# A change to a kernel

A Trainium2 kernel in Tile. Each change is traced through the code before it is run; then its result is given, and at the end why.

## The inputs

From the reference program:

~~~python
D_MODEL = 1024
BATCH = 1
SEQ = 1024
DEPTH = 2
GRID_W = 64
CTX_LEN = 256
EPS = 1e-6
N_MOD = 6
RET_HEADS = 4
RET_DK = 128
RET_DV = 128
RET_CHUNK = 128
ROPE_BASE = 10000.0
FNET_GROUPS = 4
FNET_CH = 128
DN_HEADS = 4
DN_DK = 128
DN_DV = 128
DN_CHUNK = 64
DN_CONV = 3
SGU_GROUPS = 4
SGU_CH = 128
SGU_CHUNK = 128
MOE_GROUPS = 4
MOE_EXP_PER_GROUP = 8
MOE_EXPERTS = MOE_GROUPS * MOE_EXP_PER_GROUP
MOE_TOP_K = 2
MOE_HIDDEN = 512
MOE_BLOCK = 128
RET_QK = RET_HEADS * RET_DK
RET_V = RET_HEADS * RET_DV
FNET_W = FNET_GROUPS * FNET_CH
E_K = RET_QK
E_V = 2 * RET_QK
E_G = 2 * RET_QK + RET_V
E_F = 2 * RET_QK + 2 * RET_V
EVEN_IN = E_F + FNET_W
EVEN_MIX = RET_V + FNET_W
DN_QK = DN_HEADS * DN_DK
DN_V = DN_HEADS * DN_DV
SGU_W = SGU_GROUPS * SGU_CH
O_K = DN_QK
O_V = 2 * DN_QK
O_Z = 2 * DN_QK + DN_V
O_A = O_Z + DN_V
O_U = O_A + 4 * DN_HEADS
O_S = O_U + SGU_W
ODD_IN = O_S + SGU_W
ODD_MIX = DN_V + SGU_W
kernel_name = 'hybrid_prefix_diffusion_block'
F32 = jnp.float32
~~~

The reference program's inputs, by name, type and shape:

~~~text
x: float32 [1, 1024, 1024]
c: float32 [1, 1024]
ctx: float32 [1, 256, 1024]
c_ctx: float32 [1024]
norm1_w: float32 [2, 1024]
norm2_w: float32 [2, 1024]
ada_w: float32 [2, 1024, 6144]
ada_b: float32 [2, 6144]
even_w_in: float32 [1, 1024, 2560]
ret_decay_logit: float32 [1, 2, 4]
ret_gn_w: float32 [1, 512]
even_w_out: float32 [1, 1024, 1024]
odd_w_in: float32 [1, 1024, 3088]
dn_conv_w: float32 [1, 3, 1536]
dn_a_log: float32 [1, 2, 4]
dn_dt_bias: float32 [1, 2, 4]
dn_norm_w: float32 [1, 128]
sgu_w: float32 [1, 4, 128, 128]
sgu_b: float32 [1, 4, 128]
odd_w_out: float32 [1, 1024, 1024]
router_g_w: float32 [2, 1024, 4]
router_g_b: float32 [2, 4]
router_e_w: float32 [2, 1024, 32]
router_e_b: float32 [2, 32]
moe_w_gate: float32 [2, 32, 1024, 512]
moe_w_up: float32 [2, 32, 1024, 512]
moe_w_down: float32 [2, 32, 512, 1024]
final_norm_w: float32 [1024]
~~~

## The kernel

This version passes the check below. Parts that the changes do not touch are left out, as marked.

~~~python
import math
from contextlib import ExitStack
import numpy as np
import concourse.bass as bass
import concourse.tile as tile
from concourse import mybir
F32 = mybir.dt.float32
F32R = mybir.dt.float32r
BF16 = mybir.dt.bfloat16
F16 = mybir.dt.float16
I32 = mybir.dt.int32
AF = mybir.ActivationFunctionType
OP = mybir.AluOpType
AX = mybir.AxisListType
PSUM = bass.MemoryType.PSUM
DRAM = bass.MemoryType.DRAM
P = 128
D = 1024
KD = D // P
# ... lines 20 to 29 left out
OUTW, SLOTS, DMAM, POOLQ, THIRD = 0, ("x", "c0", "cy", "kx1", "R32"), 0, 0, 1
# ... lines 31 to 76 left out
class InOrder:
    def __init__(self, core, name, engine, keep):
        self.core, self.name, self.engine, self.keep, self.last = core, name, engine, keep, None
    def __getattr__(self, op):
        def call(*a, **k):
            r = getattr(self.engine, op)(*a, **k)
            if self.keep:
                if self.last is not None:
                    self.core.emit.after(r, self.last)
                self.last = r
            self.core.note(self.name, op, a, k)
            if LOG is not None:
# ... lines 89 to 91 left out
class Ordered:
    PLAIN = (AF.Copy, AF.Identity, AF.Square)
    def __init__(self, emit, nc):
        self.emit = emit
        names = ("tensor", "vector", "scalar", "gpsimd", "sync")
        for i, n in enumerate(names):
            setattr(self, n, InOrder(self, n, getattr(nc, n), i < 3))
        self.t = dict.fromkeys(names, 0.0)
        self.done, self.used, self.slots, self.bufs = {}, {}, {}, {}
        self.end, self.dma, self.table = 0.0, 0.0, None
    def cost(self, eng, op, out, ins, func):
# ... lines 103 to 110 left out
        if eng == "scalar":
            c = 0.02 + n / 1060
            if func is not None and func not in self.PLAIN and func != self.table:
# ... lines 114 to 117 left out
    def free(self, tag, m):
        for key, l in self.slots.items():
            if key.startswith(tag + "_"):
# ... lines 121 to 123 left out
    def note(self, eng, op, a, k):
# ... lines 125 to 129 left out
        acc = k.get("accum_out")
        ins = [x for x in aps if x is not out and x is not acc]
# ... lines 132 to 134 left out
        if out.space != DRAM and out.name not in self.done:
# ... lines 136 to 140 left out
            l.append(out.name)
        start = max(self.t[eng], ready) if eng != "gpsimd" or POOLQ else ready
        free = self.t[eng]
# ... lines 144 to 156 left out
        if acc is not None:
# ... lines 158 to 162 left out
        self.gen, self.prio, self.low, self.when, self.n, self.at, self.over = gen, prio, low, when, 0, 0.0, False
        self.slots = ()
class Weave:
    def __init__(self, core):
        self.core, self.live = core, []
    def start(self, gen, prio, low=False, when=None, after=None):
        x = Part(gen, prio, low, when)
        if after is not None:
            x.at = self.core.done[after.name]
        self.live.append(x)
        self.live.sort(key=lambda x: x.prio)
        return x
    def step(self, x):
# ... lines 176 to 178 left out
        x.at, x.slots = self.core.end, ()
        if y is self:
# ... lines 181 to 184 left out
        elif y is not None:
# ... lines 186 to 189 left out
    def able(self, x):
        return x.when is None or x.when()
# ... lines 192 to 212 left out
    def finish(self, *xs):
        self.until(lambda: all(x.over for x in xs))
# ... lines 215 to 220 left out
class Emit:
# ... lines 222 to 234 left out
    def rsqrt_steps(self, pool, x, n, name, scale=1.0, eps=EPS):
        v = self.nc.vector
        xe = pool.tile([P, n], F32, name=name + "_x", tag=name + "_x")
        xh = pool.tile([P, n], F32, name=name + "_h", tag=name + "_h")
        y = pool.tile([P, n], F32, name=name + "_y", tag=name + "_y")
        s = xe
        v.tensor_scalar(out=xe, in0=x, scalar1=scale, scalar2=eps, op0=OP.mult, op1=OP.add)
        yield
        v.tensor_scalar(out=xh, in0=xe, scalar1=-0.5, scalar2=None, op0=OP.mult)
        v.tensor_scalar(out=s.bitcast(I32), in0=xe.bitcast(I32), scalar1=1, scalar2=None, op0=OP.logical_shift_right)
# ... lines 245 to 247 left out
        for _ in range(3):
            v.tensor_tensor(out=s, in0=y, in1=y, op=OP.mult)
            yield
            v.tensor_tensor(out=s, in0=s, in1=xh, op=OP.mult)
            yield
            v.scalar_tensor_tensor(out=y, in0=s, scalar=1.5, in1=y, op0=OP.add, op1=OP.mult)
            yield
        return y
    def after(self, inst, other):
        self.tc.add_manual_dep(inst.ins, other.ins.name, mybir.DependencyInfo(mybir.DependencyClass.NoSync, mybir.DependencyReason.DATA), reason="order")
    def split(self, pool, raw, shape, name, after=None):
        hi = pool.tile(shape, F32R, name=name + "h", tag=name + "h")
        lo = pool.tile(shape, F32R, name=name + "l", tag=name + "l")
        a = self.nc.scalar.activation(hi, raw, AF.Copy)
        b = self.nc.vector.tensor_tensor(out=lo, in0=raw, in1=hi.bitcast(F32), op=OP.subtract)
        if after:
            self.after(a, after[0])
            self.after(b, after[1])
# ... lines 266 to 277 stand in the diff
            self.cst = st.enter_context(tc.tile_pool(name="cst", bufs=1))
            self.dr = st.enter_context(tc.tile_pool(name="dr", bufs=1, space=DRAM))
            self.rt = st.enter_context(tc.tile_pool(name="rt", bufs=1))
            self.consts()
            self.ada_setup()
            self.xs = [self.t["ctx"][0, 0:128], self.t["ctx"][0, 128:256]] + [self.t["x"][0, i * 128:(i + 1) * 128] for i in range(8)]
            self.rawn = 2112
            self.tags = {"op": ("op", 2), "lg": ("lg", 1)}
            with tc.tile_pool(name="raw", bufs=4, reuse_waits="tile") as self.raw:
                self.layer0_a()
                if upto <= 1:
                    return
                self.layer0_b()
                if upto <= 2:
                    self.nc.sync.dma_start(self.dbg["x1"], self.x1_d)
                    self.nc.sync.dma_start(self.dbg["h2"], self.h2_d)
                    self.nc.sync.dma_start(self.dbg["lgt"], self.lgt)
                    return
# ... lines 296 to 301 left out
    def consts(self):
# ... lines 303 to 307 left out
        self.one = self.cst.tile([P, 1], F32, name="one1")
        nc.vector.memset(self.one, 1.0)
# ... lines 310 to 323 left out
    def ada_begin(self, c):
# ... lines 325 to 330 left out
        nc.scalar.activation(self.cs[:, :, 0:2], cc.rearrange("p a k -> p k a"), AF.Silu)
    def ada_steps(self, layer, blk, pool, ps):
        nc, t = self.nc, self.t
        box = {}
        def step(k):
            w = self.raw.tile([P, self.rawn], F32, name="raw", tag="raw")[:, 0:2048]
# ... lines 337 to 357 left out
            S, A, nw = [(self.Sc, self.Ac, self.n1c), (self.S2c, None, None), (None, self.A2c, self.n2c)][blk]
            for i in range(2):
                if S is not None:
                    nc.vector.tensor_copy(col(S[:, layer, i]), tv[:, :, 2 * blk:2 * blk + 2, i])
                if A is not None:
                    j = 2 if blk == 0 else 0
                    nc.vector.scalar_tensor_tensor(out=col(A[:, layer, i]), in0=tv[:, :, j:j + 2, i], scalar=1.0, in1=col(nw[:, layer]), op0=OP.add, op1=OP.mult)
# ... lines 365 to 369 left out
    def bcast(self, pool, src, name, bufs=None):
# ... lines 371 to 399 left out
    def modulate(self, layer, i, hT, xt):
# ... lines 401 to 403 left out
        hi, lo = [h[:, :, o:o + P] for h in hT[b]]
# ... lines 405 to 407 left out
        nc.scalar.activation(hi, xt, AF.Copy)
        nc.vector.tensor_tensor(out=lo, in0=xt, in1=hi.bitcast(F32), op=OP.subtract)
    def hT_pool(self, st, name):
        hp = st.enter_context(self.tc.tile_pool(name=name, bufs=1, reuse_waits="tile"))
        return [tuple(hp.tile([P, KD, n], F32R, name=f"{name}{x}{b}") for x in "hl") for b, (t0, n) in enumerate(BLKS)]
    def wpiece(self, pool, W, c0, n=2):
        nc = self.nc
        raw = self.raw.tile([P, self.rawn], F32, name="raw", tag="raw")[:, 0:KD * n * P].rearrange("p (k c) -> p k c", k=KD)
# ... lines 416 to 418 left out
    def layer0_a(self):
# ... lines 420 to 427 left out
        pool = lambda s, **k: s.enter_context(tc.tile_pool(reuse_waits="tile", **k))
        with ExitStack() as st:
            self.hst = ExitStack()
            h01 = pool(self.hst, name="hT", bufs=1)
            self.ada_begin(pool(st, name="ada", bufs=1))
            h2 = pool(st, name="hT2", bufs=1)
            hT = [tuple((h2 if b == 2 else h01).tile([P, KD, n], F32R, name=f"hT{x}{b}") for x in "hl") for b, (t0, n) in enumerate(BLKS)]
# ... lines 435 to 437 left out
            wsp = pool(st, name="w", bufs=3)
            sg = pool(st, name="sg", bufs=2)
            ps = pool(st, name="ips", bufs=1, space=PSUM)
            bg = []
            with ExitStack() as s2:
# ... lines 443 to 450 left out
                def wv_half(h):
                    raw = self.raw.tile([P, self.rawn], F32, name="raw", tag="raw")[:, 0:2048].rearrange("p (k c) -> p k c", k=KD)
                    nc.sync.dma_start(raw, W[:, 1024 + h * 256:1280 + h * 256].rearrange("(k p) c -> p k c", p=P))
                    c = slice(h * 256, h * 256 + 256)
# ... lines 455 to 457 left out
                for i, f in enumerate(self.ada_steps(0, 0, sg, ps)):
# ... lines 459 to 463 left out
                self.modulate(0, 0, hT, xt.pop(0))
                wv_half(1)
                xt[2] = self.norm_T(wk, ps, xload(2))
                self.modulate(0, 1, hT, xt.pop(1))
                for blk in ((0, 1), (0, 2), (1, 0), (1, 1), (1, 2)):
                    bg += self.ada_steps(*blk, sg, ps)
                for i in range(10):
                    if i + 3 < 10:
                        xt[i + 3] = self.norm_T(wk, ps, xload(i + 3))
                    if i + 2 < 10:
                        self.modulate(0, i + 2, hT, xt.pop(i + 2))
                    b, o = self.place(i)
                    acc = ps.tile([P, 512], F32, name="acc", tag="acc", bufs=4)
                    for c in (slice(0, 256), slice(256, 512)) if i == 0 else (slice(0, 512),):
                        for k in range(KD):
                            self.mm3(acc[:, c], hT[b][0][:, k, o:o + P], hT[b][1][:, k, o:o + P], wvh[:, k, c], wvl[:, k, c], k == 0, k == KD - 1)
# ... lines 480 to 482 left out
                    if i >= 5:
                        bg.pop(0)()
            self.inproj0(st, hT, W, wsp, sg, ps, bg, pool)
    def inproj0(self, st, hT, W, wsp, sg, ps, bg, pool):
        tc, nc, t = self.tc, self.nc, self.t
        rp = pool(st, name="rp", bufs=1)
        fst = ExitStack()
# ... lines 490 to 500 left out
        for g in range(4):
            ch_todo.setdefault(g + 1, []).append(lambda g=g: ch_todo.setdefault(g + 2, []).insert(0, self.fnet(g, ft[g], fp, ps, chcs, tok, tokc)))
# ... lines 503 to 507 left out
        for u, (s, b) in enumerate(units):
# ... lines 509 to 524 left out
            acc = ps.tile([P, 512], F32, name="acc", tag="acc", bufs=4)
            for k in range(KD):
                self.mm3(acc[:, 0:n], wh[:, k, :], wl[:, k, :], hT[b][0][:, k, :], hT[b][1][:, k, :], k == 0, k == KD - 1)
# ... lines 528 to 531 left out
            if bg and (b or s % 2):
                bg.pop(0)()
            if ret:
                ret.pop(0)()
            if s == 15 and b < 2:
                drain(self.load_wout(None, t["even_w_out"][0], self.wsc, [(1,), (0, 3)][b], self.wo_at))
            if b == 2:
                for f in ch_todo.pop(s, []):
# ... lines 540 to 542 left out
    def evac0(self, what, ch, b, t0, n, acc, sg, rope):
# ... lines 544 to 553 left out
        else:
            nc.scalar.activation(e[:, 0:n], acc[:, 0:n], AF.Silu if what == "g" else AF.Copy)
        nc.gpsimd.dma_start(dst[ch * P:(ch + 1) * P, t0:t0 + n], e[:, 0:n])
    def fnet(self, g, ft, fp, ps, chcs, tok, tokc):
# ... lines 558 to 571 left out
        A, S = OP.add, OP.subtract
        c = float(np.sqrt(np.float64(0.5)))
        re, im = slice(0, 128), slice(128, 256)
        tt(out=Y[:, 0:4], in0=X[:, 0:4], in1=X[:, 4:8], op=A)
        tt(out=Y[:, 4:8], in0=X[:, 0:4], in1=X[:, 4:8], op=S)
        Z = fp.tile([P, 8, 256], F32, name="fx", tag="fx")
        tt(out=Z[:, 0:2], in0=Y[:, 0:2], in1=Y[:, 2:4], op=A)
        tt(out=Z[:, 2:4], in0=Y[:, 0:2], in1=Y[:, 2:4], op=S)
        tt(out=Z[:, 4, re], in0=Y[:, 4, re], in1=Y[:, 6, im], op=A)
        tt(out=Z[:, 4, im], in0=Y[:, 4, im], in1=Y[:, 6, re], op=S)
        tt(out=Z[:, 6, re], in0=Y[:, 4, re], in1=Y[:, 6, im], op=S)
        tt(out=Z[:, 6, im], in0=Y[:, 4, im], in1=Y[:, 6, re], op=A)
        M = ac
        tt(out=M[:, 0], in0=Y[:, 5], in1=Y[:, 7], op=S)
        tt(out=M[:, 1], in0=Y[:, 5], in1=Y[:, 7], op=A)
        tt(out=Z[:, 5, re], in0=M[:, 0, re], in1=M[:, 1, im], op=A)
        tt(out=Z[:, 5, im], in0=M[:, 0, im], in1=M[:, 1, re], op=S)
        tt(out=Z[:, 7, re], in0=M[:, 1, re], in1=M[:, 0, im], op=A)
        tt(out=Z[:, 7, im], in0=M[:, 1, im], in1=M[:, 0, re], op=S)
        G = fp.tile([P, 8, 256], F32, name="fx", tag="fx")
        tt(out=G[:, 0], in0=Z[:, 0], in1=Z[:, 1], op=A)
        tt(out=G[:, 4], in0=Z[:, 0], in1=Z[:, 1], op=S)
        tt(out=G[:, 2, re], in0=Z[:, 2, re], in1=Z[:, 3, im], op=A)
        tt(out=G[:, 2, im], in0=Z[:, 2, im], in1=Z[:, 3, re], op=S)
        tt(out=G[:, 6, re], in0=Z[:, 2, re], in1=Z[:, 3, im], op=S)
        tt(out=G[:, 6, im], in0=Z[:, 2, im], in1=Z[:, 3, re], op=A)
        stt = v.scalar_tensor_tensor
        stt(out=G[:, 1], in0=Z[:, 5], scalar=c, in1=Z[:, 4], op0=OP.mult, op1=A)
        stt(out=G[:, 5], in0=Z[:, 5], scalar=-c, in1=Z[:, 4], op0=OP.mult, op1=A)
        stt(out=G[:, 3, re], in0=Z[:, 7, im], scalar=c, in1=Z[:, 6, re], op0=OP.mult, op1=A)
        stt(out=G[:, 3, im], in0=Z[:, 7, re], scalar=-c, in1=Z[:, 6, im], op0=OP.mult, op1=A)
        stt(out=G[:, 7, re], in0=Z[:, 7, im], scalar=-c, in1=Z[:, 6, re], op0=OP.mult, op1=A)
        stt(out=G[:, 7, im], in0=Z[:, 7, re], scalar=c, in1=Z[:, 6, im], op0=OP.mult, op1=A)
# ... lines 605 to 649 left out
    def ret_begin(self, ps):
        tc, nc = self.tc, self.nc
        self.b0 = ExitStack()
        b0 = self.b0.enter_context(tc.tile_pool(name="b0", bufs=1, side="right", reuse_waits="tile"))
# ... lines 654 to 656 left out
        wk = self.wk0 = self.b0.enter_context(tc.tile_pool(name="wk0", bufs=2, side="right", reuse_waits="tile"))
        order = [1, 0] + list(range(9, 1, -1))
        st = [None]
        def step(j):
# ... lines 661 to 664 left out
            self.ret_step(new, st[0], kv, 1)
            nc.gpsimd.dma_start(self.SB_d[nn], new.rearrange("p h c -> p (h c)"))
            st[0] = new
# ... lines 668 to 684 left out
    def ret_step(self, new, old, kv, d):
        if old is None:
# ... lines 687 to 690 left out
    def layer0_b(self):
        tc, nc, t = self.tc, self.nc, self.t
        pool = lambda s, **k: s.enter_context(tc.tile_pool(reuse_waits="tile", **k))
        with ExitStack() as st:
            b1 = pool(st, name="b1", bufs=1)
            wk = pool(st, name="wk", bufs=2)
            ps = pool(st, name="bps", bufs=1, space=PSUM)
            self.SF = None
            m, o = {}, {}
            for s in range(12):
# ... lines 701 to 705 left out
                if 0 < s < 11:
                    drain(self.out_rows(0, wk, 1 if s < 3 else 0))
                    x = self.outproj(0, wk, ps, s - 1, *m.pop(s - 1))
                    drain(self.out_norm(0, wk, s - 1, x))
                    o[s - 1] = x
                if s > 1:
                    drain(self.router(0, wk, ps, s - 2, o.pop(s - 2), s - 2, 1 if s < 4 else 0))
# ... lines 713 to 716 left out
    def load_wout(self, pool, W, scales, qs=(1, 0, 3, 2), at={}):
        nc = self.nc
        for q in qs:
            nh, kh = divmod(q, 2)
            raw = self.raw.tile([P, self.rawn], F32, name="raw", tag="raw")[:, 0:2048].rearrange("p (k c) -> p k c", k=4)
            nc.sync.dma_start(raw, W[kh * 512:(kh + 1) * 512, nh * 512:(nh + 1) * 512].rearrange("(k p) c -> p k c", p=P))
            yield raw,
            hi, lo = at.get(q) or [pool.tile([P, 4, 512], F32R, name=f"wo{x}{q}") for x in "hl"]
            self.wo[nh, kh] = (hi, lo)
            if scales[kh * 4] is None:
                nc.scalar.activation(hi, raw, AF.Copy)
                yield
                nc.vector.tensor_tensor(out=lo, in0=raw, in1=hi.bitcast(F32), op=OP.subtract)
                yield
            else:
                for k in range(4):
                    s = scales[kh * 4 + k]
                    nc.scalar.activation(hi[:, k], raw[:, k], AF.Copy, scale=s)
                    yield
                    nc.vector.scalar_tensor_tensor(out=lo[:, k], in0=raw[:, k], scalar=s, in1=hi[:, k].bitcast(F32), op0=OP.mult, op1=OP.subtract)
# ... lines 737 to 751 left out
    def ret_chunk(self, wk, ps, n):
# ... lines 753 to 761 left out
        for d, S in ((0, SF), (1, SB)):
            if S is not None:
# ... lines 764 to 770 left out
        for h in range(4):
            l = [(qd[:, d, h, :], S[:, h, :]) for d, S in ((0, SF), (1, SB)) if S is not None] + [(sm[:, h, :], vv[:, h, :])]
            for i, (a, b) in enumerate(l):
# ... lines 774 to 811 left out
    def outproj(self, layer, wk, ps, n, mh, ml, between=lambda: None):
# ... lines 813 to 816 left out
        for nh in range(2):
            op = ps.tile([P, 512], F32, name="op", tag=self.tags["op"][0], bufs=self.tags["op"][1])
            for i, k in enumerate((4, 5, 6, 7, 0, 1, 2, 3)):
                wh, wl = self.wo[nh, k // 4]
                self.mm3(op, mh[:, k, :], ml[:, k, :], wh[:, k % 4, :], wl[:, k % 4, :], i == 0, i == KD - 1, between)
            c = slice(nh * 512, nh * 512 + 512)
# ... lines 823 to 840 left out
    def router(self, layer, wk, ps, i, x, n, which):
# ... lines 842 to 854 left out
        xT = wk.tile([P, KD, P], F32, name="h2T", tag="h2T", bufs=1)
        for half in range(2):
# ... lines 857 to 859 left out
            nc.scalar.activation(xT[:, half * 4:half * 4 + 4], tp, AF.Copy)
# ... lines 861 to 863 left out
        for k in range(KD):
            nc.tensor.matmul(lg, lhsT=xT[:, k, :], rhs=self.wra[:, k, :], start=(k == 0), stop=(k == KD - 1))
        v.scalar_tensor_tensor(out=self.lgt[:, i, :], in0=lg, scalar=self.rn.pop(n), in1=self.rk, op0=OP.mult, op1=OP.add)
    def chunk_T(self, pool, src, n, tag, bufs=None):
# ... lines 868 to 870 left out
    def flat(self, pool, src, tag, bufs=None):
# ... lines 872 to 874 left out
    def route_begin(self, layer, t0):
        nc, t = self.nc, self.t
        rt = self.rt
        NT = 10 - t0
        f = lambda n, *sh, dt=F32: rt.tile([P, *sh], dt, name=n, tag=n)
        self.lgt, self.tokg, self.key, self.gx8 = f("lgt", NT, 36), f("tokg", NT, 2, 2), f("key", 2, NT), f("rank", 2, NT)
        self.lsum, self.crun, self.cnt = f("lsum", 64), f("crun", 32), f("cnt", 32)
        self.sidx, self.gidx, self.desc = f("sidx", 32, dt=I32), f("gidx", 32, dt=I32), f("desc", 8)
# ... lines 883 to 888 left out
    def route_part(self, ps, a, n, tag):
# ... lines 890 to 892 left out
        NT = self.lgt.shape[1]
        last = a + n == NT
        tl = slice(a, a + n)
        scr = self.raw.tile([P, self.rawn], F32, name="raw", tag="raw")
        at = [0]
# ... lines 898 to 914 left out
        def first_max(x, k, ds):
# ... lines 916 to 918 left out
            tt(out=e, in0=e, in1=bc(ds[:, None, :], n, k), op=OP.mult)
            red(out=r, in_=e, op=OP.max, axis=AX.X)
            tt(out=o, in0=bc(ds[:, None, :], n, k), in1=bc(r[:, :, None], n, k), op=OP.is_equal)
# ... lines 922 to 936 left out
        for o in (o1, o2):
            f = sm(n, 4, 8)
            tt(out=f, in0=bc(og[:, :, :, None], n, 4, 8), in1=bc(o[:, :, None, :], n, 4, 8), op=OP.mult)
            oh.append(f.rearrange("p n g e -> p n (g e)"))
# ... lines 941 to 955 left out
        if last:
# ... lines 957 to 962 left out
        Bs = [sm(P) for _ in range(2 if n == 1 else 3)]
# ... lines 964 to 972 left out
        def add(col):
            c = slice(col, col + 32)
            if a == 0:
                v.tensor_copy(self.lsum[:, c], ls[:, c])
            else:
                tt(out=self.lsum[:, c], in0=ls[:, c], in1=self.lsum[:, c], op=OP.add)
# ... lines 979 to 981 left out
        if last:
            self.route_dve = self.slot_index(self.rt, self.lsum[:, 0:32], self.sidx, self.gidx, 32)
# ... lines 984 to 1004 left out
    def route_end(self, wk, xp, ps):
        nc = self.nc
        v = nc.vector
        NT = self.lgt.shape[1]
# ... lines 1009 to 1011 left out
        def sm(*sh, dt=F32):
            n[0] += 1
            return xp.tile([P, *sh], dt, name=f"v{n[0]}")
        self.ovi, self.ovl, self.osi, self.ogi = sm(32, dt=I32), sm(2, 20), sm(20, dt=I32), sm(20, dt=I32)
# ... lines 1016 to 1052 left out
        v.memset(self.ovl, 0.0)
        g = NT // 2
        ind = sm(g, 2, 20)
        for q in range(4):
# ... lines 1057 to 1066 left out
            tt(out=self.ovl, in0=ls, in1=self.ovl, op=OP.add)
        self.slot_index(xp, self.ovl[:, 0], self.osi, self.ogi, 20)
    def slot_index(self, w, lf, sidx, gidx, n):
# ... lines 1070 to 1073 left out
        v.tensor_copy(sidx, e)
        return v.tensor_scalar(out=gidx, in0=sidx, scalar1=1, scalar2=None, op0=OP.arith_shift_right)
    def moe(self, layer, t0, tail=None):
        tc, nc, t = self.tc, self.nc, self.t
        v = nc.vector
        NT = 10 - t0
# ... lines 1080 to 1083 left out
        with ExitStack() as st:
            pool = lambda **k: st.enter_context(tc.tile_pool(reuse_waits="tile", **k))
# ... lines 1086 to 1090 left out
            xp = pool(name="xp", bufs=1)
            ps = pool(name="mps", bufs=1, space=PSUM)
            NX = 3
            xe = []
            for i in range(NX):
                xe.append(xp.tile([P, D], F32, name=f"xe{i}"))
                nc.gpsimd.memset(xe[i], 0.0)
            nw = [0]
            def load(src):
                nw[0] += 1
                if nw[0] <= NW:
                    w = mw.tile([P, 2048], F32, name="mx", tag="mx", bufs=NW)
                elif nw[0] % 3:
                    w = self.raw.tile([P, self.rawn], F32, name="raw", tag="raw")[:, 0:2048]
                else:
                    w = mw.tile([P, 2048], F32, name="mw", tag="mw")
                w = w.rearrange("p (k c) -> p k c", k=4)
                nc.sync.dma_start(w, src.rearrange("o (k p) c -> p (o k) c", p=P))
                return w
            def gather(x, idx):
                nc.gpsimd.indirect_dma_start(out=x, out_offset=None, in_=h2, in_offset=bass.IndirectOffsetOnAxis(ap=idx, axis=0),
                                             bounds_check=h2.shape[0] - 1, oob_is_err=False)
            def scatter(y, idx):
                nc.gpsimd.indirect_dma_start(out=self.y2_d, out_offset=bass.IndirectOffsetOnAxis(ap=idx, axis=0), in_=y, in_offset=None,
                                             bounds_check=2 * NR - 1, oob_is_err=False)
            def halves(e):
                r = [W[e, h * 512:(h + 1) * 512, :] for W in (WG, WU) for h in range(2)]
                return r + [WD[e, :, h * 512:(h + 1) * 512] for h in range(2)]
            head = [(self.route_act, self.route_dve)] * 6
            def parts(w):
                for k in range(0, 4, 2):
# ... lines 1122 to 1131 stand in the diff
                        nc.tensor.transpose(tp[:, k, :], x[:, (h * 4 + k) * P:(h * 4 + k + 1) * P], self.ident)
# ... lines 1133 to 1148 stand in the diff
                v.tensor_tensor(out=a, in0=a, in1=u, op=OP.mult)
                return a
            def act_T(a):
                tp = ps.tile([P, 4, P], F32, name="at", tag="tp", bufs=2)
                for k in range(4):
                    nc.tensor.transpose(tp[:, k, :], a[:, k * P:(k + 1) * P], self.ident)
                return self.split(wk, tp, [P, 4, P], "aT")
            def down(aT, w, gate):
                y = wk.tile([P, D], F32, name="ye", tag="ye", bufs=NY)
# ... lines 1158 to 1164 stand in the diff
            have = []
            def ahead(n):
                while todo and len(have) < n:
                    have.append(load(todo.pop(0)))
            def first(e):
                ahead(10)
                w = [have.pop(0) for _ in range(6)]
                if e + 1 < 32:
                    gather(xe[(e + 1) % NX], self.gidx[:, e + 1:e + 2])
                acc = gate_up(rows_T(xe[e % NX]), w)
                return act(*acc), w[4:]
            def second(e, a, w):
                y = down(act_T(a), w, self.lsum[:, 32 + e:33 + e])
                scatter(y, self.sidx[:, e:e + 1])
            gather(xe[0], self.gidx[:, 0:1])
            cur = first(0)
            over = self.route_end(wk, xp, ps)
# ... lines 1182 to 1219 stand in the diff
            with tc.For_i(4, nov, 1) as j:
                v.scalar_tensor_tensor(out=sel, in0=self.iota[:, None, 0:20].to_broadcast([P, 2, 20]), scalar=jc, in1=self.ovl, op0=OP.is_equal, op1=OP.mult)
                v.tensor_reduce(out=one, in_=sel, op=OP.add, axis=AX.X)
# ... lines 1223 to 1229 stand in the diff
    def layer1_ws(self):
        nc = self.nc
        W = self.t["odd_w_in"][0]
        self.ws = []
        for cols in ([(2576, 264)], [(2840, 248), (2048, 16)]):
            raw = self.raw.tile([P, 2112], F32, name="raw", tag="raw")
            r3 = raw.rearrange("p (k c) -> p k c", k=KD)
            o = 0
            for c0, m in cols:
                nc.sync.dma_start(r3[:, :, o:o + m], W[:, c0:c0 + m].rearrange("(k p) c -> p k c", p=P))
                o += m
            hi, lo = [self.wring.tile([P, 2112], F32R, name="wr" + x, tag="raw") for x in "hl"]
            self.after(nc.scalar.activation(hi, raw, AF.Copy), self.moe_act)
            nc.vector.tensor_tensor(out=lo, in0=raw, in1=hi.bitcast(F32), op=OP.subtract)
            self.ws.append([w.rearrange("p (k c) -> p k c", k=KD) for w in (hi, lo)])
    def layer1(self):
        tc, nc, t = self.tc, self.nc, self.t
# ... lines 1247 to 1261 left out
        pool = lambda s, **k: s.enter_context(tc.tile_pool(reuse_waits="tile", **k))
        self.tags = {"op": ("acc", 2), "lg": ("x", 3)}
        with ExitStack() as s1:
            h12 = pool(s1, name="hU", bufs=1)
            h0st, ckst = ExitStack(), ExitStack()
            h0 = pool(h0st, name="hU0", bufs=1, side="right")
            hT = [tuple((h12 if b else h0).tile([P, KD, n], F32R, name=f"hU{x}{b}") for x in "hl") for b, (t0, n) in enumerate(BLKS)]
# ... lines 1269 to 1271 left out
            with ExitStack() as st:
                raw = pool(st, name="raw1", bufs=2)
                cp = pool(st, name="cp1", bufs=1)
                sg = pool(st, name="sg1", bufs=2)
                self.abt = cp.tile([P, 10, 16], F32, name="abt")
                self.smv = cp.tile([P, 8, 4, 2], F32, name="smv")
                s2 = ExitStack()
                rest = self.boundary(pool(s2, name="nx1", bufs=2), sg, ps, hT)
                self.inproj1(hT, raw, cp, sg, ps, pool, h0st, ckst, wo_at, rest, s2)
# ... lines 1281 to 1285 left out
    def out0(self, b1, wk, ps, wo_at):
# ... lines 1287 to 1291 left out
        for i in range(10):
# ... lines 1293 to 1295 left out
            if 0 < i < 9:
                n = ORDER1[i - 1]
                drain(self.out_rows(1, wk, 0))
                hh[i - 1] = self.outproj(1, wk, ps, n, *self.mm.pop(i - 1))
                drain(self.out_norm(1, wk, n, hh[i - 1]))
            if i > 1:
                drain(self.router(1, wk, ps, i - 2, hh.pop(i - 2), ORDER1[i - 2], 0))
                if i - 2 in (2, 5, 7):
                    drain(self.route_part(ps, *{2: (0, 3, "c0"), 5: (3, 3, "c0"), 7: (6, 2, "c0")}[i - 2]))
    def out1(self, b1, wk, ps, wo_at):
# ... lines 1306 to 1311 left out
        for i in range(8):
            n = ORDER1[i]
            wv.until(lambda: i in self.mm and all(x.over for x in self.routers[:max(0, i - 2)]))
            wv.finish(rows, *w[:2 if i == 0 else 4])
            self.outing = i
            x = self.outproj(1, wk, ps, n, *self.mm.pop(i), wv.pump)
            for l, g in ((self.norms, self.out_norm(1, wk, n, x)), (self.routers, self.router(1, wk, ps, i, x, n, 0))):
                l.append(wv.start(g, 2, when=lambda y=l[-1:]: all(z.over for z in y), after=x))
            if i in (2, 5, 7):
                part = self.route_part(ps, *{2: (0, 3, "c0"), 5: (3, 3, "c0"), 7: (6, 2, "c0")}[i])
                last = wv.start(part, 3, when=lambda y=self.routers[-1]: y.over)
        wv.finish(last, *self.norms)
    def delta_chain(self, ck, ps, d, order):
        S = ck.tile([P, 4, P], F32, name=f"S{d}", bufs=1)
        for j, n in enumerate(order):
# ... lines 1327 to 1329 left out
    def boundary(self, wk, sg, ps, hT):
        nc = self.nc = Ordered(self, self.tc.nc)
        at = list(range(2, 10)) + [0, 1]
        ld, xs = {}, {}
        bn = iter(())
        for i in range(-LEAD, 10):
# ... lines 1336 to 1344 left out
            if 3 <= i + 3 < 10:
                xs[i + 3] = self.combine(at[i + 3], *ld.pop(i + 3))
# ... lines 1347 to 1351 left out
            for _ in bn:
                pass
            if 0 <= i + 3 < 3:
                xs[i + 3] = self.combine(at[i + 3], *ld.pop(i + 3))
            next(gen, 0)
            if 0 <= i + 1 < 10:
                for _ in self.norm_in(ps, at[i + 1], xn, hT):
# ... lines 1359 to 1367 left out
        for _ in bn:
# ... lines 1369 to 1392 left out
    def norm_in(self, ps, i, xn, hT):
# ... lines 1394 to 1396 left out
        hi, lo = [h[:, :, o:o + P] for h in hT[b]]
        xt = xn.rearrange("p (k c) -> p k c", k=KD)
        for half in range(2):
# ... lines 1400 to 1405 left out
            s = slice(half * 4, half * 4 + 4)
            nc.scalar.activation(hi[:, s], xt[:, s], AF.Copy)
            nc.vector.tensor_tensor(out=lo[:, s], in0=xt[:, s], in1=hi[:, s].bitcast(F32), op=OP.subtract)
            yield
    def inproj_s(self, sg, ps, i, hT):
# ... lines 1411 to 1413 left out
        if i == 1:
            acc = ps.tile([P, 512], F32, name="acc", tag="acc", bufs=2)
            w = self.ws[1]
            for _ in range(3):
                yield
            for k in range(KD):
                self.mm3(acc[0:16, 0:256], w[0][:, k, 248:264], w[1][:, k, 248:264], hT[0][0][:, k, :], hT[0][1][:, k, :], k == 0, k == KD - 1)
# ... lines 1421 to 1429 left out
        for half, w in enumerate(self.ws):
            acc = ps.tile([P, 512], F32, name="acc", tag="acc", bufs=2)
            for k in range(KD):
                self.mm3(acc[:, 0:264], hT[b][0][:, k, o:o + P], hT[b][1][:, k, o:o + P], w[0][:, k, :], w[1][:, k, :], k == 0, k == KD - 1)
# ... lines 1434 to 1464 left out
    def inproj1(self, hT, raw, cp, sg, ps, pool, h0st, ckst, wo_at, rest, s2):
        next(rest)
# ... lines 1467 to 1472 left out
        pst, gst = ExitStack(), ExitStack()
# ... lines 1474 to 1505 left out
        def chain():
# ... lines 1507 to 1511 left out
            for d, o in enumerate((list(range(10)), [1, 0] + list(range(9, 1, -1)))):
# ... lines 1513 to 1527 left out
        next(rest)
        for x in two:
            for _ in x:
                pass
        next(rest)
        rest = wv.start(rest, 0)
        for s, b in units:
            what, ch = names[s]
            conv = {"k": 4, "v": 8, "q": 0}.get(what)
            if (s, b) == (0, 0):
                wv.finish(rest)
# ... lines 1539 to 1543 left out
                gate = wv.start(gates(), 1)
# ... lines 1545 to 1549 left out
                for i, n in enumerate(order):
                    prep.append(wv.start(self.dn_prep(pp, third if i % 3 == 2 or not THIRD else [pp], third, ps, n), 2, when=lambda i=i: ready(i)))
            if s >= 2 and THIRD and not third and gate.over:
                gst.close()
                third.append(pool(pst, name="pp3", bufs=1))
            if s in pieces:
                wv.finish(pieces[s])
# ... lines 1557 to 1560 left out
            if s >= 12 and self.co is None and all(x.over for x in (*prep, *convs.values())):
                chain()
            t0, n = BLKS[b]
            acc = ps.tile([P, 512], F32, name="acc", tag="acc", bufs=2)
            for k in range(KD):
                self.mm3(acc[:, 0:n], w[s][:, 0, k, :], w[s][:, 1, k, :], hT[b][0][:, k, :], hT[b][1][:, k, :], k == 0, k == KD - 1, wv.pump)
            if conv is None:
                e = sg.tile([P, 512], F32, name="e", tag="e")
                nc.scalar.activation(e, acc, AF.Silu if what == "z" else AF.Gelu)
                nc.gpsimd.dma_start((self.zT_d if what == "z" else self.uT_d)[ch * P:(ch + 1) * P, t0:t0 + n], e)
            else:
                wv.finish(*[x for (c, i), x in convs.items() if c < s - 1 and (i > 0) == (b > 0)])
                old = [x for (_, i), x in convs.items() if i != 1][-2:-1]
                c = convs[s, b] = wv.start(self.conv1(sg, cp, ps, what, ch, b, n, conv, cw, acc), 3, low=True, when=lambda old=old: all(x.over for x in old))
                wv.step(c)
            if s == 19:
                self.wo_parts.append(wv.start(self.load_wout(None, t["odd_w_out"][0], self.wsc, (2 - b,), wo_at), 4))
            if s == 12 and b == 1:
                sgu = wv.start(sgus(), 4)
        if self.co is None:
            wv.finish(*prep, *convs.values())
            chain()
        wv.finish(sgu)
        self.inputs = True
        if not OUTW:
            wv.finish(*self.wo_parts)
            wv.until(lambda: min(self.steps) > 6)
            first = self.dn_out(self.co, ps, 0)
            next(first)
            self.nc = tc.nc
            drain(first)
    def conv1(self, sg, cp, ps, what, ch, b, n, conv, cw, acc):
        nc = self.nc
        v = nc.vector
        L = NCTX if b == 0 else NLAT
# ... lines 1596 to 1616 left out
        nc.scalar.activation(y, y, AF.Silu)
# ... lines 1618 to 1634 left out
        for m in range(L // P):
            nc.tensor.matmul(p[:, m:m + 1], lhsT=xr[:, m * P:(m + 1) * P], rhs=self.one, start=True, stop=True)
# ... lines 1637 to 1701 left out
    def dn_decay(self, dp, order):
        nc = self.nc
        for j in range(0, 10, 2):
            l = []
            for n in order[j:j + 2]:
                for d in range(2):
# ... lines 1708 to 1710 left out
                    l.append((n, d, g))
# ... lines 1712 to 1737 left out
    def dn_prep(self, pp, p3, third, ps, n):
# ... lines 1739 to 1764 left out
        A, Al, T, U = {}, {}, {}, {}
        for d in range(2):
            A[d], Al[d], T[d], U[d] = [p3[0].tile([P, 4, P], F16, name=f"{x}16{d}", tag=f"{x}16{d}", bufs=(2 if THIRD else 2) if p3[0] is pp else 1) for x in ("A", "L", "T", "U")]
            v.tensor_tensor(out=AT[d], in0=kk, in1=AT[d], op=OP.mult)
            nc.scalar.activation(T[d], AT[d], AF.Copy, scale=4096.0)
        for d in range(2):
            v.tensor_tensor(out=A[d], in0=T[d], in1=m4(self.idm), op=OP.subtract)
            v.tensor_tensor(out=U[d], in0=A[d], in1=m4(self.lv0[:, 1 - d, :]), op=OP.mult)
# ... lines 1773 to 1775 left out
        yield U[1], ("x", 2)
        for d in range(2):
            tq = ps.tile([P, 4, P], F16, name="tq", tag="x", bufs=3)
            for h in range(4):
                self.nc.tensor.transpose(tq[:, h, :], U[d][:, h, :], self.id16)
            nc.scalar.activation(T[d], tq, AF.Copy)
        for l in range(1, 7):
# ... lines 1783 to 1785 left out
            for d in range(2):
                Tc = self.half(T[d], l, d)
                for h in range(4):
                    self.nc.tensor.matmul(blk(pq[:, d])[:, h], lhsT=A[d][:, h, :], rhs=Tc[:, h], start=True, stop=True)
# ... lines 1790 to 1793 left out
            for d in range(2):
                tu = ps.tile([P, 2, 4, 64], F32, name="tu", tag="x", bufs=3)
                pm = self.pm[l, d]
                pc, Uc = self.half(pm, l, d), self.half(U[d], l, 1 - d)
                for h in range(4):
                    self.nc.tensor.matmul(blk(tu[:, 0])[:, h], lhsT=U[d][:, h, :], rhs=pc[:, h], start=True, stop=True)
# ... lines 1800 to 1832 left out
    def dn_chunk(self, wk, ps, n, d, S, j):
# ... lines 1834 to 1843 left out
        U = self.flat(wk, self.U_d[2 * n + d], "U")
# ... lines 1845 to 1944 left out
            y = self.raw.tile([P, self.rawn], F32, name="raw", tag="raw")[:, 0:2048].rearrange("p (a d) -> p a d", a=2)
# ... lines 1946 to 1975 left out
~~~

## The check

Each version is built for the chip and then run in the instruction-level simulator with its race detector on. The run must end, and the outputs must be finite and agree with the reference within bounds. A version can fail by a data race, a semaphore race, a deadlock, NaN or inf, wrong values, a read of memory that it has not written, or a refusal by the build. The simulator fills memory that was never written with NaN and refuses most reads of bytes that still belong to an earlier tile. Tile gives a tile its slot at its first write; tiles of one tag take their slots in the order in which the code first writes them, while other ready work may be reordered; a deadlock over slots is found when the kernel is built.

## Change 1, to the kernel above

~~~diff
--- before.py
+++ after.py
@@ -266,12 +266,13 @@
         return hi, lo
     def mm3(self, ps, lh, ll, rh, rl, start, stop, between=lambda: None):
         m = self.nc.tensor.matmul
-        m(ps, lhsT=lh, rhs=rh, start=start, stop=False)
+        a = m(ps, lhsT=lh, rhs=rh, start=start, stop=False)
         between()
-        m(ps, lhsT=lh, rhs=rl, start=False, stop=False)
+        b = m(ps, lhsT=lh, rhs=rl, start=False, stop=False)
         between()
-        m(ps, lhsT=ll, rhs=rh, start=False, stop=stop)
+        c = m(ps, lhsT=ll, rhs=rh, start=False, stop=stop)
         between()
+        return a, b, c
     def run(self, upto=99):
         tc, nc = self.tc, self.nc
         with ExitStack() as st:
@@ -1122,10 +1123,9 @@
                     hi, lo = self.split(ms, w[:, k:k + 2], [P, 2, 512], "mw", head.pop() if head else None)
                     for j in range(2):
                         yield k + j, hi[:, j], lo[:, j]
-            def xT_tiles():
-                return [wk.tile([P, KD, P], F32R, name=x, tag=x) for x in ("xTh", "xTl")]
-            def rows_T(x, to=None):
-                xh, xl = to or xT_tiles()
+            def rows_T(x):
+                xh = wk.tile([P, KD, P], F32R, name="xTh", tag="xTh")
+                xl = wk.tile([P, KD, P], F32R, name="xTl", tag="xTl")
                 for h in range(2):
                     tp = ps.tile([P, 4, P], F32, name="xt", tag="tp", bufs=2)
                     for k in range(4):
@@ -1133,16 +1133,18 @@
                     nc.scalar.activation(xh[:, h * 4:h * 4 + 4], tp, AF.Copy)
                     v.tensor_tensor(out=xl[:, h * 4:h * 4 + 4], in0=tp, in1=xh[:, h * 4:h * 4 + 4].bitcast(F32), op=OP.subtract)
                 return xh, xl
+            def half_up(xT, w, nm, a=None, after=None):
+                a = a or ps.tile([P, 512], F32, name=nm, tag=nm, bufs=2)
+                for h in range(2):
+                    for k, hi, lo in parts(w[h]):
+                        q = h * 4 + k
+                        m = self.mm3(a, xT[0][:, q], xT[1][:, q], hi, lo, q == 0, q == 7)
+                        if after is not None:
+                            for x in m:
+                                self.after(x, after)
+                return a
             def gate_up(xT, w):
-                acc = []
-                for i, nm in enumerate("gu"):
-                    a = ps.tile([P, 512], F32, name=nm, tag=nm, bufs=2)
-                    for h in range(2):
-                        for k, hi, lo in parts(w[2 * i + h]):
-                            q = h * 4 + k
-                            self.mm3(a, xT[0][:, q], xT[1][:, q], hi, lo, q == 0, q == 7)
-                    acc.append(a)
-                return acc
+                return [half_up(xT, w[2 * i:2 * i + 2], nm) for i, nm in enumerate("gu")]
             def act(g, u):
                 a = wk.tile([P, 512], F32, name="act", tag="act")
                 nc.scalar.activation(a, g, AF.Silu)
@@ -1158,7 +1160,7 @@
                 for h in range(2):
                     acc = ps.tile([P, 512], F32, name="dn", tag="dn", bufs=2)
                     for k, hi, lo in parts(w[h]):
-                        self.mm3(acc, aT[0][:, k], aT[1][:, k], hi, lo, k == 0, k == 3)
+                        self.moe_mm = self.mm3(acc, aT[0][:, k], aT[1][:, k], hi, lo, k == 0, k == 3)[2]
                     self.moe_act = nc.scalar.activation(y[:, h * 512:(h + 1) * 512], acc, AF.Copy, scale=gate)
                 return y
             todo = [s for e in range(32) for s in halves(slice(e, e + 1))]
@@ -1182,38 +1184,56 @@
             if not tail:
                 self.final_pre(lambda: mw.tile([P, 2048], F32, name="mx", tag="mx", bufs=NW))
             for e in range(32):
-                nxt = first(e + 1) if e < 31 else rows_T(xe[32 % NX])
+                nxt = first(e + 1) if e < 31 else cur
                 if e > 0:
                     next(over, 0)
                 if e == 30:
                     gather(xe[32 % NX], self.ogi[:, 0:1])
-                second(e, *cur)
+                if e < 31:
+                    second(e, *cur)
                 cur = nxt
             if tail:
                 tail()
-            self.moe_rest(wk, xp, xe, (cur, xT_tiles()), load, halves, gather, scatter, rows_T, gate_up, act, act_T, down)
+            self.moe_rest(wk, xp, ps, xe, cur, load, halves, gather, scatter, rows_T, half_up, act, act_T, down)
             if not tail:
                 self.final(wk)
-    def moe_rest(self, wk, xp, xe, xT, load, halves, gather, scatter, rows_T, gate_up, act, act_T, down):
+    def moe_rest(self, wk, xp, ps, xe, cur, load, halves, gather, scatter, rows_T, half_up, act, act_T, down):
         tc, nc = self.tc, self.nc
         v = nc.vector
         why = "computed on the chip from counts that bound it"
         nov = nc.values_load(self.ovi[0:1, 20:21], min_val=0, max_val=20, skip_runtime_bounds_check_because=why)
-        def block(xT, j, si, gate, ahead=None, to=None):
+        a, wd = cur
+        A = [wk.tile([P, 512], F32, name="act", tag="act"), a]
+        U = [ps.tile([P, 512], F32, name="u", tag="u", bufs=2) for _ in range(2)]
+        def weights(j):
             e = nc.values_load(self.ovi[0:1, j], engines=[mybir.EngineType.SP], min_val=0, max_val=31, skip_runtime_bounds_check_because=why)
-            if ahead:
-                gather(*ahead)
-            w = [load(s) for s in halves(bass.ds(e, 1))]
-            a = act(*gate_up(xT, w))
-            if ahead:
-                rows_T(ahead[0], to)
-            scatter(down(act_T(a), w[4:], gate), si)
-        with ExitStack() as st:
-            for j in range(4):
-                st.enter_context(tc.If(nov > j))
-                c = slice(j, j + 1)
-                block(xT[j % 2], c, self.osi[:, c], self.ovl[:, 1, c], (xe[j % 2], self.ogi[:, j + 1:j + 2]) if j < 3 else None, xT[1 - j % 2])
-            st.enter_context(tc.If(nov > 4))
+            return halves(bass.ds(e, 1))
+        def up(j, x, i, gap=lambda: None):
+            xT = rows_T(x)
+            s = weights(j)
+            w = [load(y) for y in s[:2]]
+            g = half_up(xT, w, "g")
+            nc.scalar.activation(A[i], g, AF.Silu)
+            gap()
+            half_up(xT, [load(y) for y in s[2:4]], "u", U[i], self.moe_mm)
+        def finish(j, i, w, si, gate):
+            if w is None:
+                w = [load(y) for y in weights(j)[4:]]
+                v.tensor_tensor(out=A[i], in0=A[i], in1=U[i], op=OP.mult)
+            scatter(down(act_T(A[i]), w, gate), si)
+        def level(j, *last):
+            with tc.If(nov > j) as c:
+                if j < 4:
+                    if j < 3:
+                        gather(xe[j % 3], self.ogi[:, j + 1:j + 2])
+                    up(slice(j, j + 1), xe[(j + 2) % 3], j % 2, lambda: finish(*last))
+                    level(j + 1, slice(j, j + 1), j % 2, None, self.osi[:, j:j + 1], self.ovl[:, 1, j:j + 1])
+                else:
+                    finish(*last)
+                    rest()
+            with c.Else():
+                finish(*last)
+        def rest():
             jc, one, sel = xp.tile([P, 1], F32, name="jc"), xp.tile([P, 2], F32, name="lfo"), xp.tile([P, 2, 20], F32, name="sel")
             si, gi = [xp.tile([P, 1], I32, name=x) for x in ("sio", "gio")]
             v.memset(jc, 4.0)
@@ -1223,7 +1243,9 @@
                 self.slot_index(wk, one[:, 0:1], si, gi, 1)
                 v.tensor_scalar(out=jc, in0=jc, scalar1=1.0, scalar2=None, op0=OP.add)
                 gather(xe[0], gi)
-                block(rows_T(xe[0], xT[0]), bass.ds(j, 1), si, one[:, 1:2])
+                up(bass.ds(j, 1), xe[0], 0)
+                finish(bass.ds(j, 1), 0, None, si, one[:, 1:2])
+        level(0, None, 1, wd, self.sidx[:, 31:32], self.lsum[:, 63:64])
     def layer1_pre(self):
         self.wst = ExitStack()
         self.wring = self.wst.enter_context(self.tc.tile_pool(name="wring", bufs=4, side="right", reuse_waits="tile"))
~~~

### Trace

1. Hunks in order.
   - `mm3` now returns its three matmuls.
   - `rows_T` makes its own `xTh`/`xTl` tiles; `xT_tiles` goes.
   - `half_up` (PSUM tags `g`, `u`) replaces the body of `gate_up` and can add order edges.
   - `down` stores `self.moe_mm`.
   - The expert loop leaves `second(31)` undone and stops transposing `xe[2]`.
   - `moe_rest` gets `A` (tag `act`), `U` (two `u` banks), `weights`, `up`, `finish`, and a recursive `level` of If/Else.
   - The `For_i` body uses `up` and `finish`; `level(0, None, 1, wd, ...)` starts it.

2. Tail of the expert loop.
   - At e=0, `nxt = first(1)` and `second(0, *cur)` runs.
   - At e=30, `first(31)` runs, `xe[32 % 3]` = `xe[2]` is gathered with `ogi[:, 0:1]`, and `second(30)` runs.
   - At e=31, `nxt = cur` and the `second` is skipped, so `cur` = (act of 31, its two down pieces).
   - `a, wd = cur` unpacks that pair.
   - Does expert 31 always finish? `finish(None, 1, wd, sidx[:, 31:32], lsum[:, 63:64])` has the operands that `second(31)` had (32+31=63). It runs in level 0's If through `gap`, and in level 0's Else, so exactly once.

3. Row buffers at levels 0 to 3.
   - Level 0 gathers `xe[0]` with ogi 1 and reads `xe[2]`.
   - Level 1 gathers `xe[1]` with ogi 2 and reads `xe[0]`.
   - Level 2 gathers `xe[2]` with ogi 3 and reads `xe[1]`.
   - Level 3 reads `xe[(3+2)%3]` = `xe[2]` and gathers nothing.
   - Each read meets the gather made one level earlier. The overwritten buffer was last read by `rows_T` of expert 30, expert 31 and level 0 respectively, and Tile tracks that read before write. Out-of-range rows keep earlier finite data, since `memset(xe[i], 0.0)` wrote every row.

4. Pairs `A[i]`, `U[i]`.
   - Level 0: Silu into `A[0]`, then `finish` of expert 31 on `A[1]` = `a`, which already holds act(g,u); `w` is not None, so no second multiply. Then `U[0]` is filled.
   - Level 1: Silu into `A[1]`, whose last reader was expert 31's `act_T`; the gap does `finish(0)`, multiplying `A[0]` by `U[0]`; then `U[1]` is filled.
   - Level 2: Silu into `A[0]` after the gap of level 1 read it; the gap finishes 1; `U[0]` is refilled after level 1's gap read it.
   - Level 3 mirrors level 1.
   - Level 4: `finish` of block 3 on `A[1]`, `U[1]`, then the loop on index 0.
   - Level j's Else finishes block j-1 with pairs that the enclosing If wrote. No path reads an unwritten tile.

5. Is each overflow block finished once?
   - nov=0: Else of level 0, expert 31 only.
   - nov=2: level 0 finishes 31, level 1 finishes 0, Else of level 2 finishes 1.
   - nov=4: levels 0 to 3 finish 31, 0, 1, 2; Else of level 4 finishes 3.
   - nov=6: level 4 finishes 3 and the loop does 4 and 5.
   - `osi` and `ovl` columns match j in each.

6. Slots of `act` and `u`.
   - `act`: in the passing loop `first(e+1)` writes its act tile before `second(e)` reads the previous one, so it is likely, though not printed, that at least two slots exist. Now `a` and `A[0]` are the two; nothing printed later asks for a third.
   - `u`: `bufs=2`; expert 31's bank was read by its `act`, so `U[0]` and `U[1]` take both. `half_up` in `moe_rest` passes `U[i]`, so no other `u` tile is asked for. Banks remain tp 2, g 2, u 2, dn 2 = 8.

7. Raw slots, with `wd` now held across `tail()` and into the Ifs.
   - 32 × 6 = 192 loads, so `wd` is loads 191 (191%3=2, `raw`) and 192 (`mw`).
   - `layer1_ws` takes two `raw` tiles and frees them by its own split; its `activation` waits on `moe_act` of `second(30)`, which does not need `wd`.
   - Level 0 takes 193 and 194 (`raw`), then after the finish 195 (`mw`) and 196 (`raw`). `raw` has four slots, so three serve even if 191 were held until the Else had closed.
   - Could 195 lack an `mw` slot while 192 is read in both branches? The `mw` pool's depth is left out. With one slot, and a release only after the Else, the build would find a cycle. Neither condition is printed, so this remains a risk, not a finding.

8. PE order edges. `self.after(x, after)` ties the `u` matmuls to `moe_mm`, the last matmul of the down just emitted by `gap()`; the argument is evaluated after the gap.
   - Could that close a cycle? `down` needs `A` of the previous block, its `U`, and its own loads, all written earlier in the code. The `u` weights are loaded afterwards and split after the down's splits, so slots of `ms` turn over in the same order.
   - In the loop, `moe_mm` comes from the finish of block 3, outside `For_i`. It is a NoSync edge on the same engine and points backward in program order; the handling of an edge across the loop is not printed.

9. Accumulation. `half_up` gives start at q=0 and stop at q=7 over h=0,1, the same sequence as before, into one bank. By the Trainium skill (PSUM), `first_mm` clears bits of its own bank only; `g`, `U[0]`, `U[1]` and `dn` are separate banks, so the interleaved groups do not disturb each other. The skill also warns that engines sharing a bank collide; Tile serializes such pairs, and DVE reads `U[i]` while PE works in other banks.

10. Operand legality.
   - `finish` multiplies SBUF `A[i]` by PSUM `U[i]` into SBUF: one PSUM input on VectorE, which the PSUM page permits.
   - Silu from PSUM `g` into SBUF is the same as in `act`.
   - `weights` loads the expert number to SP only, and only `nc.sync` uses it. `s` in `up` stays live while the gap loads another number; each is its own value.
   - `a or ps.tile(...)` gets None or a tile.
   - Each `c.Else()` directly follows its own If, and the recursion has its own `c`.

11. Weighing. No certain fault follows from the printed lines: data, indices, pairs and banks agree on nov=0, 2, 4 and 6. The riskiest new access is the write of `A[1]` by level 1's Silu over expert 31's activation, closed by level 0's gap, `lambda: finish(*last)`, which reads it first. The leftover risk is the builder's handling of tiles shared by If and Else, which would show as a slot deadlock. A pass is the forecast.

Verdict before the run: it passes the check (chance of passing: 74 in 100).

### Result

The version deadlocked.

~~~text
DeadlockException: Deadlock detected!
Tile raw_11597 (needed by I-11574, BassTileConditionalBlock from kernel.py::1225) is waiting for a slot of tag 'raw' (without tag= or offset=, a tile's tag is its name) of pool 'raw' (bufs=4); only 1 of that tag's slots is held (by raw_11216), but this control-flow block can't start until as many are free as its body uses.
If the tiles on a line above must be live at the same time, raise bufs= for their tag or give some of them another tag.
  line 1994, in kernel: with tile.TileContext(nc) as tc:
~~~

## Trying a fix

Line 1225 is level's `with tc.If(nov > j) as c:`; raw_11597 is a weight load in its body. That body loads far more than four `raw` tiles, and as the message puts it the block can't start until as many are free as its body uses, while raw_11216 holds one. Trace step 7 numbers `wd` as loads 191 (`raw`) and 192 (`mw`). Both are filled before level 0's If but last read by `finish(*last)` inside it or its Else, so 191, surely raw_11216, cannot be released until that whole block, the nested `level(j + 1, ...)` Ifs included, has run. The change's `if e < 31:` and the handed-on `wd` set this off. Expert 31's down pieces must be loaded inside each branch, as the overflow blocks already do. Running its down earlier would undo the overlap; moving only load 191 would leave 192 in `mw` with the same slip.

~~~diff
--- before.py
+++ after.py
@@ -1164,5 +1164,5 @@
                     self.moe_act = nc.scalar.activation(y[:, h * 512:(h + 1) * 512], acc, AF.Copy, scale=gate)
                 return y
-            todo = [s for e in range(32) for s in halves(slice(e, e + 1))]
+            todo = [s for e in range(32) for s in halves(slice(e, e + 1))][:-2]
             have = []
             def ahead(n):
@@ -1171,5 +1171,5 @@
             def first(e):
                 ahead(10)
-                w = [have.pop(0) for _ in range(6)]
+                w = [have.pop(0) for _ in range(6 if e < 31 else 4)]
                 if e + 1 < 32:
                     gather(xe[(e + 1) % NX], self.gidx[:, e + 1:e + 2])
@@ -1203,5 +1203,5 @@
         why = "computed on the chip from counts that bound it"
         nov = nc.values_load(self.ovi[0:1, 20:21], min_val=0, max_val=20, skip_runtime_bounds_check_because=why)
-        a, wd = cur
+        a, wd = cur[0], halves(slice(31, 32))[4:]
         A = [wk.tile([P, 512], F32, name="act", tag="act"), a]
         U = [ps.tile([P, 512], F32, name="u", tag="u", bufs=2) for _ in range(2)]
@@ -1219,7 +1219,7 @@
         def finish(j, i, w, si, gate):
             if w is None:
-                w = [load(y) for y in weights(j)[4:]]
+                w = weights(j)[4:]
                 v.tensor_tensor(out=A[i], in0=A[i], in1=U[i], op=OP.mult)
-            scatter(down(act_T(A[i]), w, gate), si)
+            scatter(down(act_T(A[i]), [load(y) for y in w], gate), si)
         def level(j, *last):
             with tc.If(nov > j) as c:
~~~

With 190 loads before the blocks, expert 31 pops its four gate and up pieces and no weight tile crosses the If in `raw` or `mw`. Each branch loads the two down pieces and consumes them there. `act` and `u` tiles still cross, but level 0 asks for one new `act` and two `u`, which fit. Remaining risks are the builder's handling of `A` and `U` first written inside nested Ifs, and the `moe_mm` order edge that enters `For_i`; either could have been hidden. Chance of passing: 72 in 100.

The patched version passed the check.

The pass shows that the nested Ifs can start when neither down piece of expert 31 is held across them. It does not show that both had to move: the message reports only `raw`, and the depth of `mw` is left out, so "the same slip" for load 192 is a guess. The `mw` half was not run alone, and the patched version was not run on a chip. "surely raw_11216" is an inference, since the message names no load. The patch cures the fault for the check and keeps the overlap of expert 31's down with block 0. It gives up loading these two pieces ahead of the branches.

## Why change 1 failed

The rule comes from the message: a control-flow block that uses none of the held tiles can't start until as many of the tag's slots are free as its body uses, up to all of them. A tile filled outside and last read inside can give its slot back only after the block has run, so an If nested in that body that needs the whole ring and does not itself use that tile, as level 1's here, can never start. Before the change, `second(31)` read both down pieces ahead of the first If, so neither had a reader inside it.

On a chip. The build stops while the instructions are being ordered, so no program exists and nothing reaches a chip.

The trace in hindsight. Step 7 went wrong. It placed load 191 in `raw` correctly, then cleared the pool with "three serve even if 191 were held until the Else had closed". That counted only level 0's own loads 193, 194 and 196. It left out `level(j + 1, ...)`, which stands inside the same `with tc.If(nov > j) as c`. Level 1's first load, 197 (197 % 3 = 2), is already the fourth `raw` tile.

The block waits for the slots of its whole body at once. With that rule, the printed `wd`, level 0's two uses of `finish(*last)`, the nested `level(j + 1, ...)` and `bufs=4` are enough to see the fault.

The step came near with `mw` and load 192, but cleared the pool that failed. The patched version lacks that `mw` risk too, since neither down piece is loaded before the Ifs. Step 11 named the right symptom, a slot deadlock, but blamed tiles shared by If and Else in general, and its forecast of a pass was wrong.

To carry over. When a change carries a pool tile loaded outside an If to a reader inside it, or to one that must wait for it, take each If, nested ones included, that starts while the tile is held and does not itself use it, count that tag's tiles over its whole body, nested branches included, and check that they fit in the slots left beside the held tile.
